# A change to a kernel

A Trainium2 kernel in raw Bass. Each change is traced through the code before it is run; then its result is given, and at the end why.

## The inputs

From the reference program:

~~~python
D_MODEL = 1024
BATCH = 1
SEQ = 512
DEPTH = 2
DEC_BATCH = 1
DEC_SEQ = 64
PAST_LEN = 1024
CHUNK = 64
HEAD_DIM = 64
A_HEADS = 4
A_WIDTH = A_HEADS * HEAD_DIM
A_BAND_CHUNKS = 8
A_WINDOW = A_BAND_CHUNKS * CHUNK
REL_MAX = 128
REL_SIZE = REL_MAX + CHUNK
B_HEADS = 8
B_WIDTH = B_HEADS * HEAD_DIM
Q_BLOCK = 128
C_GROUPS = 4
C_GROUP_W = 64
C_WIDTH = C_GROUPS * C_GROUP_W
C_CHUNK = 128
N_BRANCH = 3
P_TOTAL = 3 * A_WIDTH + 3 * B_WIDTH + B_HEADS + 2 * C_WIDTH + N_BRANCH * D_MODEL
D_FF = 2752
FFN_RES = 0.5
N_MOD = 9
RMS_EPS = 1e-6
NEG_INF = -1e30
FORGET_BIAS_INIT = 3.0
kernel_name = "hybrid_streaming_encoder_step"
_drawn_inputs = setup_inputs
def setup_inputs(seed: int = 0) -> dict:
    key = jax.random.key(seed)
    ks = jax.random.split(key, 26)
    def nrm(k, shape, s=1.0):
        return jax.random.normal(k, shape, jnp.float32) * s
    a_rows = min(A_WINDOW, PAST_LEN)
    return {
        "x_prompt": nrm(ks[0], (BATCH, SEQ, D_MODEL)),
        "x_sample": nrm(ks[1], (DEC_BATCH, DEC_SEQ, D_MODEL)),
        "c_prompt": nrm(ks[2], (BATCH, D_MODEL)),
        "c_sample": nrm(ks[3], (DEC_BATCH, D_MODEL)),
        "cache_a_k": nrm(ks[4], (DEPTH, DEC_BATCH, a_rows, A_HEADS, HEAD_DIM)),
        "cache_a_v": nrm(ks[5], (DEPTH, DEC_BATCH, a_rows, A_HEADS, HEAD_DIM)),
        "cache_b_k": nrm(ks[6], (DEPTH, DEC_BATCH, PAST_LEN, B_HEADS, HEAD_DIM)),
        "cache_b_v": nrm(ks[7], (DEPTH, DEC_BATCH, PAST_LEN, B_HEADS, HEAD_DIM)),
        "cache_b_logf": jax.nn.log_sigmoid(FORGET_BIAS_INIT + nrm(ks[8], (DEPTH, DEC_BATCH, PAST_LEN, B_HEADS))),
        "w_ada": nrm(ks[9], (DEPTH, D_MODEL, N_MOD * D_MODEL), 0.5 * D_MODEL ** -0.5),
        "b_ada": nrm(ks[10], (DEPTH, N_MOD * D_MODEL), 0.02),
        "norm_g": 1.0 + nrm(ks[11], (DEPTH, 6, D_MODEL), 0.01),
        "ffn_w1": nrm(ks[12], (DEPTH, 2, D_MODEL, 2 * D_FF), D_MODEL ** -0.5),
        "ffn_w2": nrm(ks[13], (DEPTH, 2, D_FF, D_MODEL), D_FF ** -0.5),
        "w_in": nrm(ks[14], (DEPTH, D_MODEL, P_TOTAL), D_MODEL ** -0.5),
        "b_forget": FORGET_BIAS_INIT + nrm(ks[15], (DEPTH, B_HEADS), 0.1),
        "b_gate": nrm(ks[16], (DEPTH, N_BRANCH * D_MODEL), 0.02),
        "a_rel_bias": nrm(ks[17], (DEPTH, A_HEADS, REL_SIZE), 0.5),
        "c_vnorm_g": 1.0 + nrm(ks[18], (DEPTH, C_WIDTH), 0.01),
        "c_spatial_w": nrm(ks[19], (DEPTH, C_GROUPS, C_CHUNK, C_CHUNK), C_CHUNK ** -0.5),
        "c_spatial_b": 1.0 + nrm(ks[20], (DEPTH, C_GROUPS, C_CHUNK), 0.1),
        "w_br_a": nrm(ks[21], (DEPTH, A_WIDTH, D_MODEL), A_WIDTH ** -0.5),
        "w_br_b": nrm(ks[22], (DEPTH, B_WIDTH, D_MODEL), B_WIDTH ** -0.5),
        "w_br_c": nrm(ks[23], (DEPTH, C_WIDTH, D_MODEL), C_WIDTH ** -0.5),
        "w_out": nrm(ks[24], (DEPTH, D_MODEL, D_MODEL), D_MODEL ** -0.5),
    }
def setup_inputs(seed=0):
    import zlib
    import numpy as np
    out = dict(_drawn_inputs(seed))
    spreads = {}
    factors = {'cache_b_logf': 46.388,
     'norm_g': 5.156,
     'b_gate': 8.0,
     'a_rel_bias': 3.011,
     'c_vnorm_g': 22.884,
     'cache_b_v': 3.444,
     'b_forget': 4.128}
    for name, (base, spread) in spreads.items():
        noise = np.random.default_rng([zlib.crc32(name.encode()), seed]).standard_normal(out[name].shape)
        drawn = base * np.exp(spread * noise) if base else spread * noise
        out[name] = jnp.asarray(drawn.astype(out[name].dtype))
    for name, factor in factors.items():
        out[name] = (out[name] * factor).astype(out[name].dtype)
    return out
~~~

## The kernel

This version passes the check below. Parts that the changes do not touch are left out, as marked.

~~~python
import numpy as np
import concourse.bass as bass
from concourse import mybir
F32 = mybir.dt.float32
F32R = mybir.dt.float32r
ACT = mybir.ActivationFunctionType
ALU = mybir.AluOpType
AXX = mybir.AxisListType.X
P = 128
D_MODEL = 1024
SEQ = 512
DEC = 64
TOK = SEQ + DEC
HALF = TOK // 2
DEPTH = 2
# ... lines 16 to 18 left out
A_HEADS, B_HEADS = 4, 8
# ... lines 20 to 23 left out
KD = D_MODEL // P
KF = -(-D_FF // P)
N_MOD = 9
N_ADA = N_MOD * KD
NT = 5
# ... lines 29 to 34 left out
NSEG = B_PAIRS * SEGS_B + A_PAIRS * SEGS_A
PROBS = 3
STRIP = 640
EST, VAR, R1, R2, S2 = range(5)
# ... lines 39 to 50 left out
N_MODS = DEPTH * N_MOD
# ... lines 52 to 55 left out
    at, base = [0] * (len(counts[0]) - 1), {}
    for name, *n in counts:
        base[name] = tuple(at)
        at = [x + y for x, y in zip(at, n)]
    return base, tuple(at)
CHUNK_AT, (CHUNK_N,) = running(CHUNKS)
GROUP_AT, GROUP_N = running(GROUPS)
# ... lines 63 to 79 left out
N_PIECES = sum(len(x) for x in PIECES)
# ... lines 81 to 83 left out
def pieces(j, b=None):
    want = BOTH if b is None else (b,)
    return [p for p, (_, halves) in enumerate(PIECES[j]) if halves == want]
def last_piece(j, b):
    return PIECE_AT[j] + pieces(j, b)[-1]
def columns(halves):
    return slice(halves[0] * HALF, (halves[-1] + 1) * HALF)
def spans(halves):
    all_spans = [(0, 0, slice(0, HALF)), (1, 0, slice(HALF, SEQ)), (1, 1, slice(SEQ, TOK))]
    return [s for s in all_spans if s[0] in halves]
# ... lines 94 to 97 left out
class Signal:
    def __init__(self, nc, name, per_layer, slots=0, step=1):
        self.sem = nc.alloc_semaphore(name)
        self.per_layer, self.slots, self.step = per_layer, slots, step
    def done(self, l, n):
        return (l * self.per_layer + n + 1) * self.step + self.slots
    def free(self, l, n):
        return l * self.per_layer + n + 1
# ... lines 106 to 121 left out
def build_program(nc, ins, outs):
    arena = [(nc.sbuf_base + 31) // 32 * 32]
    def sb(name, shape, dt=F32, at=None):
        n = int(np.prod(shape[1:])) * 4
        if at is None:
            at = arena[0]
            arena[0] += (n + 31) // 32 * 32
        assert at + n <= nc.sbuf_usable_end, (name, at + n, nc.sbuf_usable_end)
        return nc.alloc_sbuf_tensor_at(name, shape, dt, offset=at)
    h = sb("h", [P, KD, TOK])
    x_at = arena[0]
    x_hi = sb("x_hi", [P, KD, TOK], F32R)
    xl_at = arena[0]
    x_lo = sb("x_lo", [P, KD, TOK], F32R)
    z = sb("z", [P, KD, TOK], at=x_at)
    acc_y = sb("acc_y", [P, TOK], at=xl_at)
    acc_x = sb("acc_x", [P, TOK], at=xl_at + TOK * 4)
    acc_z = sb("acc_z", [P, TOK], at=xl_at + 2 * TOK * 4)
    acc_h = sb("acc_h", [P, TOK], at=xl_at + 3 * TOK * 4)
    sq = sb("sq", [P, 2, TOK], at=xl_at + 4 * TOK * 4)
    z2 = sb("z2", [P, TOK], at=xl_at + 6 * TOK * 4)
    hz = sb("hz", [P, TOK], at=xl_at + 7 * TOK * 4)
    w_hi = sb("w_hi", [P, SLOTS, CHUNK_COLS], F32R)
    w_at = arena[0]
    w_lo = sb("w_lo", [P, SLOTS, CHUNK_COLS], F32R)
    w_in = sb("w_raw", [P, SLOTS, CHUNK_COLS], at=w_at)
    ada_w = sb("ada_w", [P, 2, 4 * ADA_COLS])
    ada_sum = sb("ada_sum", [P, ADA_COLS])
    const = sb("const", [P, NCONST, P])
    cond_s = sb("cond_silu", [P, KD, 32])
    eps_t = sb("eps", [P, 1])
    ada_all = sb("ada_all", [P, DEPTH * N_ADA, 2])
    mods = sb("mods", [P, N_MOD, KD, 2])
    norm_g = sb("norm_g", [P, DEPTH, 6, KD])
    pre_scale = sb("pre_scale", [P, 3, KD, 2])
    post_gate = sb("post_gate", [P, 3, KD, 2])
    b_gate = sb("b_gate", [P, DEPTH, 3, KD])
    f_query = sb("f_query", [P, NT, B_HEADS])
    c_stat = sb("c_stat", [P, 3, NT])
    row = sb("row", [P, 4, PROBS])
    big = arena[0]
    hid_hi = sb("hid_hi", [P, KF, TOK], F32R, at=big)
    hid_lo = sb("hid_lo", [P, KF, TOK], F32R, at=big + KF * TOK * 4)
# ... lines 165 to 173 stand in the diff
    o_lo = sb("o_lo", [P, KD, TOK], F32R, at=big + KD * TOK * 4)
    att = big + 2 * KD * TOK * 4
    m_hi = sb("m_hi", [P, KD, TOK], F32R, at=att)
    m_lo = sb("m_lo", [P, KD, TOK], F32R, at=att + KD * TOK * 4)
    sig = sb("sig", [P, 3, TOK], at=att + 2 * KD * TOK * 4)
    msum = sb("msum", [P, TOK], at=att + (2 * KD + 3) * TOK * 4)
    mtmp = sb("mtmp", [P, TOK], at=att + (2 * KD + 4) * TOK * 4)
    SC = PAST + DEC
    at = [att]
    def sa(name, shape, keep=True):
        t = sb(name, shape, at=at[0])
        if keep:
            at[0] += int(np.prod(shape[1:])) * 4
        return t
    f_rows = sa("f_rows", [B_HEADS, SEQ + SC], keep=False)
    prob = sa("prob", [P, PROBS, SC])
    prob_t = sa("prob_t", [P, 2, TOK])
    sp_at = at[0]
    decay_s = sa("decay_s", [P, 2, SC])
    decay_p = sa("decay_p", [P, 2, SEQ])
    strip = sb("strip", [P, 2, STRIP], at=sp_at)
    v_tok_c = sb("v_tok_c", [P, NT, 256], at=sp_at)
    w_mix = sb("w_mix", [P, C_GROUPS, P], at=sp_at + NT * 1024)
    c_gain = sb("c_gain", [P, 256], at=sp_at + NT * 1024 + 2048)
    c_bias = sb("c_bias", [P, 2, P], at=sp_at + NT * 1024 + 3072)
    fx = sb("fx", [P, 6, NT, B_HEADS], at=sp_at + NT * 1024 + 4096)
    cache_k = sa("cache_k", [P, PAST])
    cache_v = sa("cache_v", [P, 8, P])
    q_st = sa("q_stage", [P, TOK])
    k_st = sa("k_stage", [P, TOK])
    v_st = sa("v_stage", [P, TOK])
    nxt = sa("next", [P, 3, TOK])
    v_tok = sa("v_tok", [P, NT, P])
    o_tok = sa("o_tok", [P, NT, P])
    c_mix = sa("c_mix", [P, 2, TOK])
# ... lines 209 to 227 left out
    S = lambda *a, **k: Signal(nc, *a, **k)
    raw_full = [S(f"raw_full{s}", 0, step=16) for s in range(SLOTS)]
    hi_ready = S("hi_ready", 0)
    lo_ready = S("lo_ready", 0)
    chunk_done = S("chunk_done", 0)
    acc_free = [S(f"acc_free{s}", GROUP_N[s], 1) for s in (0, 1)]
    first_full = [S(f"first_full{s}", 0, step=16) for s in range(2 * FIRST_MODS)]
    ada_full = [S(f"ada_full{s}", 0, step=16) for s in (0, 1)]
    ada_used = S("ada_used", 0)
    ada_copied = S("ada_copied", 0)
    ada_turned = S("ada_turned", 0)
    ada_added = S("ada_added", 0)
    f2_done = S("f2_done", 0)
    alt_sil = S("alt_sil", 2)
    alt_hid = S("alt_hid", 2)
    prod_hi = S("prod_hi", 2 * KF + KD)
    prod_lo = S("prod_lo", 2 * KF + KD)
    hid_ready = S("hid_ready", 2 * KF)
    merged = S("merged", KD)
    start_sq = S("start_sq", 0)
    start_added = S("start_added", 0, 2)
    start_stat = S("start_stat", 0)
    start_est = S("start_est", 0)
    post_ready = S("post_ready", 3)
    y_half = S("y_half", N_HALVES)
    sq_ready = S("sq_ready", N_PIECES)
    z_ready = S("z_ready", N_PIECES)
    y_added = S("y_added", N_PIECES, 2)
    z_added = S("z_added", N_PIECES, 1)
    x_added = S("x_added", N_PIECES)
    h_summed = S("h_summed", 3)
    sum_h_ready = S("sum_h_ready", 3)
    sum_y_ready = S("sum_y_ready", 6)
    sum_z_ready = S("sum_z_ready", 6)
    sum_x_ready = S("sum_x_ready", 6)
    est_ready = S("est_ready", 12)
    r1_ready = S("r1_ready", 6)
# ... lines 265 to 272 stand in the diff
    small_in = S("small_in", 0, step=16)
    roll_out = S("roll_out", 2, step=16)
    mix_in = S("mix_in", 6, step=16)
    cond_ready = S("cond_ready", 1)
    eps_ready = S("eps_ready", 1)
    nxt_full = S("nxt_full", 3)
    logits_turned = S("logits_turned", 1)
    f_neg = S("f_neg", 1)
    f_exp = S("f_exp", 1)
    f_sums_in = S("f_sums_in", 1)
    f_sums = S("f_sums", 1)
    f_rows_ready = S("f_rows_ready", 1)
    vc_turned = S("vc_turned", 1)
    vc_copied = S("vc_copied", 1)
    vc_ready = S("vc_ready", 1)
    mixed = S("mixed", 1)
    mix_ready = S("mix_ready", 1)
    strip_in = S("strip_in", A_PAIRS, step=16)
    ck_in = S("ck_in", NP - 1, step=16)
    cv_in = S("cv_in", NP - 1, step=16)
    first_ck_in = S("first_ck_in", 1, step=16)
    first_cv_in = S("first_cv_in", 1, step=16)
    decay_s_in = S("decay_s_in", B_PAIRS, step=16)
    decay_p_in = S("decay_p_in", B_PAIRS, step=16)
    rows_out = S("rows_out", 1, step=16)
    q_staged = S("q_staged", NP)
    k_staged = S("k_staged", NP)
    v_staged = S("v_staged", NP)
    v_turned = S("v_turned", NP)
    v_ready = S("v_ready", NP)
    scores_ready = S("scores_ready", NSEG)
    scores_taken = S("scores_taken", NSEG, 2)
    shift_ready = S("shift_ready", NP * UNITS)
    exp_ready = S("exp_ready", NP * UNITS)
    inv_ready = S("inv_ready", NP * UNITS)
    prob_turned = S("prob_turned", NP * UNITS, PROBS)
    prob_t_ready = S("prob_t_ready", NP * UNITS, 1)
    o_summed = S("o_summed", NP * UNITS, 2)
    o_taken = S("o_taken", NP * UNITS, 1)
    o_turned = S("o_turned", NP)
    o_high = S("o_high", KD)
    o_ready = S("o_ready", KD, 1)
    oc_made = S("oc_made", 2)
    branch_done = S("branch_done", 2 * KD)
    out_kv = S("out_kv", 2 * NP, step=16)
    kv_free = S("kv_free", NP, 1)
    out_small = S("out_small", 2, step=16)
# ... lines 320 to 325 stand in the diff
    block_ctx = nc.Block()
    block = block_ctx.__enter__()
    @block.sync
    def _(sp):
        sp.dma_start(cond[:, :, :], ins["cond"]).then_inc(cond_in.sem, 16)
        sp.dma_start(h[:, :, :], ins["x"]).then_inc(h_in.sem, 16)
        for name, dst in (("const", const[:, :, :]), ("b_ada", ada_all[:, :, :])):
            sp.dma_start(dst, ins[name]).then_inc(start_in.sem, 16)
        def first_ada(m):
            for half in (0, 1):
                n0 = m * KD + half * KD // 2
                sp.dma_start(ada_first[:, n0:n0 + KD // 2, :], ins["ada"][n0:n0 + KD // 2, :, :]
                             .rearrange("t p n -> p t n")).then_inc(first_full[2 * m + half].sem, 16)
        def row_of(name, index):
            return ins[name][index:index + 1, :, :].rearrange("a p n -> (a p) n")
        def mixer_inputs(l):
            sp.dma_start(w_mix[:, :, :].rearrange("p g n -> p (g n)"), row_of("c_spatial", l)).then_inc(mix_in.sem, 16)
            sp.dma_start(cache_f[:, :, :].rearrange("p t h -> p (t h)"), row_of("cache_f", l)).then_inc(mix_in.sem, 16)
            sp.dma_start(b_forget[:, :], row_of("b_forget", l)).then_inc(mix_in.sem, 16)
            sp.dma_start(c_gain[:, :], row_of("c_gain", l)).then_inc(mix_in.sem, 16)
            sp.dma_start(c_bias[:, :, :].rearrange("p t n -> p (t n)"), row_of("c_bias", l)).then_inc(mix_in.sem, 16)
            sp.dma_start(mask[:, :, :], ins["mask"]).then_inc(mix_in.sem, 16)
            sp.dma_start(cache_k[:, :], row_of("ck_b", l * B_PAIRS)).then_inc(first_ck_in.sem, 16)
            sp.dma_start(cache_v[:, :, :].rearrange("p t n -> p (t n)"), row_of("cv_b", l * B_PAIRS)
                         ).then_inc(first_cv_in.sem, 16)
        def load(l, ph, i, src, index):
            c = chunk(l, ph, i)
            if c >= SLOTS:
                sp.wait_ge(chunk_done.sem, chunk_done.done(0, c - SLOTS))
            sp.dma_start(w_in[:, c % SLOTS, :], src[index:index + 1, :, :].rearrange("a p n -> p (a n)")
                         ).then_inc(raw_full[c % SLOTS].sem, 16)
        first_ada(0)
        for l in range(DEPTH):
            for i in range(2 * KF):
                load(l, "f1a", i, ins["f1"], l * 4 * KF + i)
# ... lines 361 to 384 left out
        for b in BOTH:
            for k in (0, KD // 2):
                sp.wait_ge(h_ready.sem, h_ready.done(DEPTH - 1, x_index(2, b, k + KD // 2 - 1)))
                sp.dma_start(outs["h"][:, k:k + KD // 2, columns((b,))], h[:, k:k + KD // 2, columns((b,))]
                             ).then_inc(out_h.sem, 16)
    @block.tensor
    def _(pe):
        credits(pe, [prob_turned, o_summed, start_added])
# ... lines 393 to 403 left out
        def pair_free(l, ph, p, i):
            pe.wait_ge(acc_free[p].sem, acc_free[p].free(l, GROUP_AT[ph][p] + i))
# ... lines 406 to 414 left out
        def split_half(out, c, t, k, hi, lo, b, first, last):
            s, cols = c % SLOTS, columns((b,))
# ... lines 417 to 420 left out
        def add_columns(out, acc, b):
            return mm(out, const[:, ONES, :], acc[:, columns((b,))], start=True, stop=True)
        def sum_of_y(l, j, b):
            pe.wait_ge(y_added.sem, y_added.done(l, last_piece(j, b)))
            add_columns(sum_y[b], acc_y, b).then_inc(sum_y_ready.sem, 1)
        def sums_of_z(l, j, b):
            if is_last(l, j):
                return
            pe.wait_ge(z_added.sem, z_added.done(l, last_piece(j, b)))
# ... lines 430 to 444 left out
        def first_group(l, ph, n, lock, rest):
# ... lines 446 to 453 left out
            for k in range(KD):
                pe.wait_ge(x_ready.sem, x_ready.done(l, x_index(n, 0, k)))
                for s in lock:
                    split_half(pair[s], chunk(l, ph, s), k, k, x_hi, x_lo, 0, k == 0, k == KD - 1)
                if k == 1 and boundary:
                    sums_of_z(*j, 1)
            for s in rest:
                chunk_ready(chunk(l, ph, s))
                for k in range(KD):
                    split_half(pair[s], chunk(l, ph, s), k, k, x_hi, x_lo, 0, k == 0, k == KD - 1)
            for group in ((0, 1), *((s,) for s in (*lock[2:], *rest))):
                for k in range(KD):
                    if group == (0, 1):
                        pe.wait_ge(x_ready.sem, x_ready.done(l, x_index(n, 1, k)))
                    for s in group:
                        r = split_half(pair[s], chunk(l, ph, s), k, k, x_hi, x_lo, 1, k == 0, k == KD - 1)
                        if k == KD - 1:
                            r.then_inc(chunk_done.sem, 1)
        def start_squares():
            for k in range(KD):
                pe.wait_ge(start_sq.sem, start_sq.done(0, k))
                for b in BOTH:
                    r = mm(pair[2][:, b, :], const[:, ONES, :], sq[:, k % 2, columns((b,))],
# ... lines 477 to 504 left out
        def ffn(l, ab, n):
            ph = "f1" + ab
            first_group(l, ph, n, (0, 1, 2), (3,))
            for i in range(2, KF):
                for p in (0, 1):
                    whole_chunk(l, ph, 2 * i + p, p, i - 1, x_hi, x_lo)
# ... lines 511 to 569 left out
        def project_tile(l, T, j):
# ... lines 571 to 575 left out
            r = split_tile(pair[p], c, k, x_hi[:, k, :], x_lo[:, k, :], k == 0, k == KD - 1)
            if k == KD - 1:
                r.then_inc(chunk_done.sem, 1)
        def project_u(l, j0, j1):
            for j in range(j0, min(j1, 2 * KD)):
# ... lines 581 to 585 left out
                r = split_tile(pair[s], c, k, x_hi[:, k, :], x_lo[:, k, :], k == 0, k == KD - 1)
# ... lines 587 to 596 left out
        def triple(l, T, following):
            def part(j0, j1):
# ... lines 599 to 603 left out
            return projected(WORK, part)
# ... lines 605 to 654 left out
        def stage(l, st, cached, seg0, work):
            base = st * UNITS
            def scores(u):
                hh, i, m, nk, _, segs = unit_shape(u, cached)
                rows, s0 = slice(hh * HD, hh * HD + HD), first_segment(u, cached)
                q = q_st[rows, i * P:i * P + m]
                for e, (c0, c1) in enumerate(segs):
                    pe.wait_ge(scores_taken.sem, scores_taken.free(l, seg0 + s0 + e))
# ... lines 663 to 671 left out
            def turn(u):
                hh, i, m, nk, nb, _ = unit_shape(u, cached)
                n = base + u
                pe.wait_ge(exp_ready.sem, exp_ready.done(l, n))
                pe.wait_ge(prob_t_ready.sem, prob_t_ready.free(l, n))
                if nb > 8:
                    pe.wait_ge(o_taken.sem, o_taken.free(l, n))
# ... lines 679 to 683 left out
            def weigh(u):
                hh, i, m, nk, nb, _ = unit_shape(u, cached)
                n, cols = base + u, slice(hh * HD, hh * HD + HD)
                pe.wait_ge(prob_t_ready.sem, prob_t_ready.done(l, n))
                pe.wait_ge(o_taken.sem, o_taken.free(l, n))
# ... lines 689 to 710 left out
            pe.wait_ge(o_ready.sem, o_ready.free(l, st))
# ... lines 712 to 730 left out
        def merge(l):
            for m in range(KD):
                whole_chunk(l, "gate", 4 * m, 0, 3 * m, x_hi, x_lo)
                whole_chunk(l, "gate", 4 * m + 1, 1, 3 * m, x_hi, x_lo)
                whole_chunk(l, "gate", 4 * m + 2, 0, 3 * m + 1, x_hi, x_lo)
                c = chunk(l, "gate", 4 * m + 3)
                chunk_ready(c)
                if m == 0:
                    pe.wait_ge(o_ready.sem, o_ready.done(l, KD - 1))
# ... lines 740 to 766 left out
    def _(act):
        credits(act, [prob_t_ready, o_taken, acc_free[0]])
        A, copy = nc.scalar.activation, nc.scalar.copy
# ... lines 770 to 779 left out
        def ffn_up(l, ab):
# ... lines 781 to 783 left out
            for i in range(KF):
                chunk_over(l, ph, 2 * i)
                A(two(sil[:, i, :]), pair[2 if i == 1 else 0], ACT.Silu
                  ).then_inc(alt_sil.sem if i == 1 else acc_free[0].sem, 1)
                if i:
                    split_hi()
                act.wait_ge(hid_ready.sem, hid_ready.done(l, mine + i))
                copy(hid_hi[:, i, :], hid[:, i, :]).then_inc(prod_hi.sem, 1)
                if i:
                    split_hi()
        def evict(l, j, p):
            o, halves = PIECES[j][p]
            n, cols = PIECE_AT[j] + p, columns(halves)
            act.wait_ge(y_added.sem, y_added.free(l, n))
            if halves == BOTH:
                A(two(sq[:, n % 2, :]), pair[o % 2], ACT.Square).then_inc(sq_ready.sem, 1)
            else:
                A(sq[:, n % 2, cols], pair[o % 2][:, halves[0], :], ACT.Square).then_inc(sq_ready.sem, 1)
            for b, g, part in spans(halves):
                r = A(z[:, o, part], pair[o % 2][:, b, part.start - b * HALF:part.stop - b * HALF], ACT.Identity,
                      scale=post_gate[:, j, o, g:g + 1])
            if 1 in halves:
                r.then_inc(acc_free[o % 2].sem, 1)
            act.drain()
            if is_last(l, j):
                act.sem_inc(z_ready.sem, 1)
            else:
                act.wait_ge(z_added.sem, z_added.free(l, n))
                A(z2[:, cols], z[:, o, cols], ACT.Square).then_inc(z_ready.sem, 1)
        def estimate(l, j, b, post):
            cols = columns((b,))
            if post:
                act.wait_ge(sum_y_ready.sem, sum_y_ready.done(l, 2 * j + b))
                A(rms[:, EST, cols], sum_y[b], ACT.Ln, scale=1.0 / D_MODEL, bias=eps_t[:, 0:1])
            else:
                act.wait_ge(s2_ready.sem, s2_ready.done(l, 2 * j + b))
                A(rms[:, EST, cols], rms[:, S2, cols], ACT.Ln, scale=1.0 / D_MODEL, bias=eps_t[:, 0:1])
# ... lines 821 to 834 stand in the diff
            for p in pieces(j):
                done(p)
                evict(l, j, p)
        def boundary(l, j, done):
            for b in BOTH:
                for p in pieces(j, b):
                    done(b, PIECES[j][p][0])
                    evict(l, j, p)
                if b == 0:
                    estimate(l, j, 0, True)
                    if not is_last(l, j):
                        split_hi()
                        estimate(l, j, 0, False)
            if is_last(l, j):
                estimate(l, j, 1, True)
                return
            nl, n = (l, j + 1) if j < 2 else (l + 1, 0)
            for k in range(KD):
                make_x(nl, n, 0, k)
                if k == 1:
                    estimate(l, j, 1, True)
                if k == 3 or k == 7:
                    split_hi()
                if k == 5:
                    estimate(l, j, 1, False)
            for k in range(KD):
                make_x(nl, n, 1, k)
        def ffn_down(l, ab, j):
            ph = "f2" + ab
            def over(o):
                if f2_tiles(o)[-1] % CHUNK_TILES == CHUNK_TILES - 1:
                    chunk_over(l, ph, f2_tiles(o)[-1] // CHUNK_TILES)
                else:
                    act.wait_ge(f2_done.sem, f2_count(l, ab, o))
            def full(o):
                for _ in range(f2_chunks_begun(o)):
# ... lines 871 to 894 left out
        def start_estimate():
            for k in range(KD):
                act.wait_ge(start_added.sem, start_added.free(0, k))
                A(sq[:, k % 2, :], h[:, k, :], ACT.Square).then_inc(start_sq.sem, 1)
            act.preload_act_table_set("natural_log_exp_and_others")
            act.wait_ge(start_stat.sem, start_stat.done(0, 0))
            A(two(rms[:, EST, :]), pair[2], ACT.Ln, scale=1.0 / D_MODEL, bias=eps_t[:, 0:1])
            act.drain()
            A(rms[:, EST, :], rms[:, EST, :], ACT.Exp, scale=-0.5).then_inc(start_est.sem, 1)
        def before_pairs(l):
            chunk_over(l, "tri", 0)
            copy(two(nxt[:, 0, :]), pair[0]).then_inc(acc_free[0].sem, 1)
# ... lines 907 to 913 left out
            A(fx[:, 2, :, :], fx[:, 1, :, :], ACT.Exp).then_inc(f_exp.sem, 1)
            act.wait_ge(vc_turned.sem, vc_turned.done(l, 0))
            for t in range(NT):
                m = P if t < 4 else DEC
                src = ps[0:m, 5 + t // 2, (t % 2) * 256:(t % 2) * 256 + 256]
                A(v_tok_c[0:m, t, :], src, ACT.Square, accum_out=c_stat[0:m, 0, t:t + 1])
# ... lines 920 to 925 left out
            A(c_stat[:, 1, :], c_stat[:, 0, :], ACT.Sqrt, scale=1.0 / 256, bias=eps_t[:, 0:1]
# ... lines 927 to 940 left out
        def take_q(l, T):
            chunk_over(l, "tri", 3 * T)
            nc.scalar.mul(two(nxt[:, 0, :]), pair[0], HD ** -0.5).then_inc(acc_free[0].sem, 1)
        def take_v(l, T):
            chunk_over(l, "tri", 3 * T + 2)
            act.wait_ge(kv_free.sem, kv_free.free(l, T - 1))
            copy(two(v_st[:, :]), pair[0]).then_inc(acc_free[0].sem, 1)
# ... lines 948 to 951 left out
        def stage(l, st, cached, o_tile, last):
# ... lines 953 to 957 left out
            def expo(u):
                hh, i, m, nk, nb, _ = unit_shape(u, cached)
                p = u % PROBS
                act.wait_ge(shift_ready.sem, shift_ready.done(l, base + u))
                A(prob[0:m, p, 0:nk], prob[0:m, p, 0:nk], ACT.Exp, bias=row[0:m, 1, p:p + 1],
                  accum_out=row[0:m, 2, p:p + 1]).then_inc(exp_ready.sem, 1)
            def take_turned(u):
                hh, i, m, nk, nb, _ = unit_shape(u, cached)
                n = base + u
                act.wait_ge(prob_turned.sem, prob_turned.done(l, n))
                act.wait_ge(o_summed.sem, o_summed.free(l, n))
                part = nk % P
                full = nb - 1 if part else nb
                r = copy(prob_t[:, u % 2, 0:full * m], turned[:, 0:full * m])
                if part:
                    src = turned[0:part, full * m:nb * m] if full < 8 else att_out[0:part, 256:256 + m]
                    r = copy(prob_t[0:part, u % 2, full * m:nb * m], src)
                r.then_inc(prob_t_ready.sem, 1)
            def take_o(u):
                hh, i, m, nk, nb, _ = unit_shape(u, cached)
# ... lines 978 to 980 left out
                A(o_tok[0:m, i, hh * HD:hh * HD + HD], att_out[0:m, 0:HD], ACT.Copy,
                  scale=row[0:m, 3, u % PROBS:u % PROBS + 1]).then_inc(o_taken.sem, 1)
# ... lines 983 to 1000 left out
        def merge(l):
            act.preload_act_table(ACT.Sigmoid)
            for m in range(KD):
                g0, g1 = GROUP_AT["gate"]
                for br, (s, used, group) in enumerate(((0, 1, g1 + 3 * m - 2), (1, 0, g0 + 3 * m - 1),
                                                       (0, 1, g1 + 3 * m - 1))):
                    split_hi()
                    chunk_over(l, "gate", 4 * m + br)
                    act.wait_ge(acc_free[used].sem, acc_free[used].done(l, group))
                    A(two(sig[:, br, :]), pair[s], ACT.Sigmoid, bias=b_gate[:, l, br, m:m + 1]
                      ).then_inc(acc_free[s].sem, 1)
                split_hi()
                act.wait_ge(merged.sem, merged.done(l, m))
                copy(m_hi[:, m, :], msum[:, :]).then_inc(prod_hi.sem, 1)
        act.wait_ge(cond_in.sem, cond_in.done(0, 0))
        act.wait_ge(eps_ready.sem, eps_ready.done(0, 0))
        A(cond_s[:, :, 0:2], cond[:, :, :], ACT.Silu).then_inc(cond_ready.sem, 1)
        act.wait_ge(h_in.sem, h_in.done(0, 0))
        start_estimate()
        for _ in range(LOOKAHEAD):
            split_hi()
        act.wait_ge(small_in.sem, small_in.done(0, 1))
        for b in BOTH:
            for k in range(KD):
                make_x(0, 0, b, k)
                if b == 0 and k in (3, 7):
                    split_hi()
        for l in range(DEPTH):
            ffn_up(l, "a")
            ffn_down(l, "a", 0)
            before_pairs(l)
            for b in range(B_PAIRS):
                stage(l, b, PAST, b + A_PAIRS, True)
            stage(l, B_PAIRS, A_WIN, 0, True)
            stage(l, B_PAIRS + 1, A_WIN, 1, False)
            for c in (0, 1):
                act.wait_ge(oc_made.sem, oc_made.done(l, c))
                copy(o_hi[:, NP + c, :], nxt[:, c, :]).then_inc(o_high.sem, 1)
            act.wait_ge(kv_free.sem, kv_free.done(l, NP - 1))
            merge(l)
            out_down(l)
            ffn_up(l, "b")
# ... lines 1043 to 1049 stand in the diff
            c = begun[0]
            if c == TOTAL:
                return
            begun[0] += 1
            s = c % SLOTS
            dve.wait_ge(hi_ready.sem, hi_ready.done(0, c))
            V.tensor_tensor(w_lo[:, s, :], w_in[:, s, :], w_hi[:, s, :], ALU.subtract).then_inc(lo_ready.sem, 1)
        def ffn_up(l, ab):
            ph, at = "f1" + ab, (0 if ab == "a" else KF + KD)
            mine = 0 if ab == "a" else KF
            for i in range(KF):
                if i:
                    split_lo()
                if i == 1:
                    dve.wait_ge(alt_sil.sem, alt_sil.done(l, ab == "b"))
                else:
                    dve.wait_ge(acc_free[0].sem, acc_free[0].done(l, GROUP_AT[ph][0] + i - (i > 1)))
                dve.wait_ge(chunk_done.sem, chunk_done.done(0, chunk(l, ph, 2 * i + 1)))
                V.tensor_tensor(two(hid[:, i, :]), two(sil[:, i, :]), pair[3 if i == 1 else 1], ALU.mult
                                ).then_inc(alt_hid.sem if i == 1 else acc_free[1].sem, 1)
                dve.drain()
                dve.sem_inc(hid_ready.sem, 1)
                dve.wait_ge(prod_hi.sem, prod_hi.done(l, at + i))
                V.tensor_tensor(hid_lo[:, i, :], hid[:, i, :], hid_hi[:, i, :], ALU.subtract
                                ).then_inc(prod_lo.sem, 1)
                if i:
                    split_lo()
                if i > 1:
                    ada_finish(l, ab, i - 2)
        def add_y(l, j, p):
            o, halves = PIECES[j][p]
            n, cols = PIECE_AT[j] + p, columns(halves)
            dve.wait_ge(sq_ready.sem, sq_ready.done(l, n))
            if o == 0:
                V.tensor_copy(acc_y[:, cols], sq[:, n % 2, cols]).then_inc(y_added.sem, 1)
            else:
                dve.wait_ge(y_added.sem, y_added.done(l, n - 1))
                V.tensor_tensor(acc_y[:, cols], acc_y[:, cols], sq[:, n % 2, cols], ALU.add).then_inc(y_added.sem, 1)
        def add_z(l, j, p):
# ... lines 1089 to 1091 left out
            n, cols = PIECE_AT[j] + p, columns(halves)
            dve.wait_ge(z_ready.sem, z_ready.done(l, n))
            if o == 0:
                V.tensor_copy(acc_z[:, cols], z2[:, cols]).then_inc(z_added.sem, 1)
            else:
                dve.wait_ge(z_added.sem, z_added.done(l, n - 1))
                V.tensor_tensor(acc_z[:, cols], acc_z[:, cols], z2[:, cols], ALU.add).then_inc(z_added.sem, 1)
# ... lines 1099 to 1108 left out
            for p in pieces(j):
                begin(p)
                add_y(l, j, p)
                add_z(l, j, p)
                if p == after_h:
                    keep_sum_of_h(l, j)
        def newton(out, total, cols):
            est, var = rms[:, EST, cols], rms[:, VAR, cols]
            V.scalar_tensor_tensor(out=var, in0=est, scalar=-0.5 / D_MODEL, in1=est, op0=ALU.mult, op1=ALU.mult)
            dve.drain()
            V.scalar_tensor_tensor(out=var, in0=total, scalar=D_MODEL * EPS, in1=var, op0=ALU.add, op1=ALU.mult)
            dve.drain()
            return V.scalar_tensor_tensor(out=rms[:, out, cols], in0=var, scalar=1.5, in1=est,
                                          op0=ALU.add, op1=ALU.mult)
        def post_rms(l, j, b):
            dve.wait_ge(est_ready.sem, est_ready.done(l, 4 * j + (b if is_last(l, j) else 2 * b)))
            newton(R1, sum_y[b], columns((b,))).then_inc(r1_ready.sem, 1)
        def new_square(l, j, b):
            cols = columns((b,))
            r1, t = rms[:, R1, cols], rms[:, VAR, cols]
            dve.drain()
            dve.wait_ge(sum_z_ready.sem, sum_z_ready.done(l, 2 * j + b))
            V.tensor_tensor(t, r1, sum_z[b], ALU.mult)
            dve.drain()
            dve.wait_ge(sum_x_ready.sem, sum_x_ready.done(l, 2 * j + b))
            V.scalar_tensor_tensor(out=t, in0=sum_x[b], scalar=2.0, in1=t, op0=ALU.mult, op1=ALU.add)
            dve.drain()
            V.tensor_tensor(t, t, r1, ALU.mult)
            dve.drain()
            V.tensor_tensor(t, t, acc_h[:, cols], ALU.add)
            dve.drain()
            V.tensor_scalar(rms[:, S2, cols], t, 0.0, None, ALU.max).then_inc(s2_ready.sem, 1)
        def pre_rms(l, j, b):
            cols = columns((b,))
            dve.wait_ge(est_ready.sem, est_ready.done(l, 4 * j + 2 * b + 1))
# ... lines 1144 to 1157 stand in the diff
                add_z(l, j, p)
            post_rms(l, j, 0)
            if is_last(l, j):
                for p in pieces(j, 1):
                    add_y(l, j, p)
                post_rms(l, j, 1)
                return
            nl, n = (l, j + 1) if j < 2 else (l + 1, 0)
            def h_tile(b):
                return lambda k: dve.wait_ge(h_ready.sem, h_ready.done(l, x_index(j, b, k)))
            new_square(l, j, 0)
            split_lo()
            pre_rms(l, j, 0)
            for k in range(KD):
                normed(nl, n, 0, k, h_tile(0))
                if k == 0:
                    for p in pieces(j, 1):
                        add_y(l, j, p)
                        add_z(l, j, p)
                else:
                    x_low(nl, n, 0, k - 1)
                if k == 3:
                    post_rms(l, j, 1)
                    new_square(l, j, 1)
                if k == 5:
                    split_lo()
                if k == 7:
                    pre_rms(l, j, 1)
            x_low(nl, n, 0, KD - 1)
            split_lo()
            for k in range(KD):
                normed(nl, n, 1, k, h_tile(1))
                if k:
                    x_low(nl, n, 1, k - 1)
            x_low(nl, n, 1, KD - 1)
        def ffn_down(l, ab, j):
            def begin(o):
                for _ in range(f2_chunks_begun(o)):
# ... lines 1196 to 1208 left out
        def start_rms():
            dve.wait_ge(start_est.sem, start_est.done(0, 0))
            est, var = two(rms[:, EST, :]), two(rms[:, VAR, :])
            V.scalar_tensor_tensor(out=var, in0=est, scalar=-0.5 / D_MODEL, in1=est, op0=ALU.mult, op1=ALU.mult)
            dve.drain()
            V.scalar_tensor_tensor(out=var, in0=pair[2], scalar=D_MODEL * EPS, in1=var, op0=ALU.add, op1=ALU.mult)
            dve.drain()
            V.scalar_tensor_tensor(out=two(rms[:, R2, :]), in0=var, scalar=1.5, in1=est, op0=ALU.add, op1=ALU.mult)
# ... lines 1217 to 1220 left out
        def ada_add(m, src):
            dve.wait_ge(ada_turned.sem, ada_turned.done(0, m))
            mine = ada_all[:, m * KD:(m + 1) * KD, :].rearrange("p (j q) g -> p j q g", q=2)
            V.tensor_tensor(mine, src.rearrange("p (q j x) -> p j q x", q=2, j=4)[:, :, :, 0:2], mine, ALU.add
# ... lines 1225 to 1231 left out
        def modulation(l, j, g):
            return ada_all[:, (l * N_MOD + j) * KD:(l * N_MOD + j + 1) * KD, g]
        def fold_pre(l, n):
            for g in (0, 1):
                V.scalar_tensor_tensor(out=pre_scale[:, n, :, g], in0=modulation(l, 3 * n + 1, g), scalar=1.0,
                                       in1=norm_g[:, l, 2 * n, :], op0=ALU.add, op1=ALU.mult)
            dve.drain()
        def fold_post(l, n):
            for g in (0, 1):
                V.scalar_tensor_tensor(out=post_gate[:, n, :, g], in0=modulation(l, 3 * n + 2, g),
                                       scalar=1.0 if n == 1 else 0.5,
                                       in1=norm_g[:, l, 2 * n + 1, :], op0=ALU.mult, op1=ALU.mult)
            dve.drain()
        def forget(l):
# ... lines 1246 to 1252 left out
            bias = b_forget[:, :].rearrange("p (a h) -> p a h", a=1).to_broadcast((P, NT, B_HEADS))
            x, na, e, z, z2, pl = (fx[:, k, :, :] for k in range(6))
            V.tensor_tensor(x, x, bias, ALU.add)
            dve.drain()
            V.tensor_scalar(z, x, -1.0, None, ALU.mult)
# ... lines 1258 to 1260 left out
            V.tensor_scalar(z2, e, 2.0, None, ALU.add)
# ... lines 1262 to 1264 left out
            V.tensor_tensor(z, e, z2, ALU.mult)
            dve.drain()
            V.tensor_tensor(z2, z, z, ALU.mult)
            dve.drain()
            V.tensor_scalar(pl, z2, 1.0 / 17, None, ALU.mult)
            for odd in (15, 13, 11, 9, 7, 5, 3):
                dve.drain()
                V.scalar_tensor_tensor(out=pl, in0=pl, scalar=1.0 / odd, in1=z2, op0=ALU.add, op1=ALU.mult)
            dve.drain()
            V.scalar_tensor_tensor(out=pl, in0=pl, scalar=1.0, in1=z, op0=ALU.add, op1=ALU.mult)
            V.tensor_scalar(x, x, 0.0, None, ALU.min)
            dve.drain()
            V.scalar_tensor_tensor(out=logf[:, :, :], in0=pl, scalar=-2.0, in1=x, op0=ALU.mult, op1=ALU.add)
# ... lines 1278 to 1280 left out
            for t in range(2, 4):
                dve.drain()
                V.tensor_tensor(earlier_f[:, t, :], earlier_f[:, t - 1, :], logf[:, t - 1, :], ALU.add)
            for t in range(5, -1, -1):
                dve.drain()
                r = V.tensor_tensor(later_f[:, t, :], later_f[:, t + 1, :], cache_f[:, t + 1, :], ALU.add)
            r.then_inc(f_sums_in.sem, 1)
        def before_pairs(l):
            dve.wait_ge(chunk_done.sem, chunk_done.done(0, chunk(l, "tri", 1)))
            V.tensor_copy(two(nxt[:, 1, :]), pair[1]).then_inc(acc_free[1].sem, 1)
# ... lines 1291 to 1295 left out
            V.tensor_tensor(w_mix[:, :, :], w_mix[:, :, :], mask, ALU.mult)
# ... lines 1297 to 1299 left out
            for t in range(NT):
                m = P if t < 4 else DEC
                r = V.scalar_tensor_tensor(out=v_tok_c[0:m, t, :], in0=v_tok_c[0:m, t, :],
                                           scalar=c_stat[0:m, 2, t:t + 1], in1=c_gain[0:m, :],
                                           op0=ALU.mult, op1=ALU.mult)
# ... lines 1305 to 1309 left out
            for T in (0, 1):
                V.tensor_tensor(c_mix[:, T, 0:SEQ].rearrange("p (t n) -> p t n", t=4),
                                ps[:, 5 + T, :].rearrange("p (t n) -> p t n", t=4),
                                c_bias[:, T:T + 1, :].to_broadcast((P, 4, P)), ALU.add)
                r = V.tensor_tensor(c_mix[:, T, SEQ:TOK], ps[:, 7, T * DEC:(T + 1) * DEC], c_bias[:, T, 0:DEC],
                                    ALU.add)
# ... lines 1316 to 1318 left out
        def take_k(l, T):
            dve.wait_ge(chunk_done.sem, chunk_done.done(0, chunk(l, "tri", 3 * T + 1)))
            V.tensor_copy(two(nxt[:, 1, :]), pair[1]).then_inc(acc_free[1].sem, 1)
            dve.drain()
        def stage_k(l, st):
            dve.wait_ge(o_summed.sem, o_summed.done(l, st * UNITS - 1))
            dve.wait_ge(kv_free.sem, kv_free.free(l, st))
            V.tensor_copy(k_st[:, :], nxt[:, 1, :]).then_inc(k_staged.sem, 1)
        def stage(l, st, cached, seg0, o_tile, last):
            base = st * UNITS
            is_b = cached == PAST
            def logits(u):
# ... lines 1331 to 1338 left out
                for e, (c0, c1) in enumerate(segs):
                    out, bank = prob[0:m, p, c0:c1], score[(s0 + e) % 2][0:m, 0:c1 - c0]
                    dve.wait_ge(scores_ready.sem, scores_ready.done(l, seg0 + s0 + e))
                    if is_b:
                        d = (decay_p if i < 4 else decay_s)[0:m, hh, c0:c1]
                        V.scalar_tensor_tensor(out=out, in0=d, scalar=f_query[0:m, i, st * 2 + hh:st * 2 + hh + 1],
                                               in1=bank, op0=ALU.add, op1=ALU.add).then_inc(scores_taken.sem, 1)
                    else:
                        c = c0 + (512 - P * i if i < 4 else 0)
                        V.tensor_tensor(out, bank, strip[0:m, hh, c:c + c1 - c0], ALU.add
                                        ).then_inc(scores_taken.sem, 1)
                dve.drain()
                if is_b:
                    diag = prob[0:m, p, nk - m:nk]
                    V.tensor_tensor(diag, diag, mask[0:m, CAUSAL, 0:m], ALU.add)
# ... lines 1354 to 1356 left out
                V.tensor_scalar(row[0:m, 1, p:p + 1], row[0:m, 0, p:p + 1], -1.0, None, ALU.mult
# ... lines 1358 to 1376 left out
            for bank, cols in ((score[0], slice(0, SEQ)), (score[1][:, 0:DEC], slice(SEQ, TOK))):
                o = [t[:, o_tile, cols] for t in (o_hi, o_lo)]
                r = V.tensor_tensor(o[1], bank, o[0], ALU.subtract)
            r.then_inc(o_ready.sem, 1)
        def merge(l):
            for m in range(KD):
                g0, g1 = GROUP_AT["gate"]
                for _ in range(4):
                    split_lo()
                dve.wait_ge(acc_free[0].sem, acc_free[0].done(l, g0 + 3 * m))
# ... lines 1387 to 1389 left out
                V.tensor_tensor(two(msum[:, :]), two(sig[:, 0, :]), pair[1], ALU.mult).then_inc(acc_free[1].sem, 1)
                dve.wait_ge(acc_free[1].sem, acc_free[1].done(l, g1 + 3 * m))
                dve.wait_ge(branch_done.sem, branch_done.done(l, 2 * m + 1))
                V.tensor_tensor(two(mtmp[:, :]), two(sig[:, 1, :]), pair[0], ALU.mult).then_inc(acc_free[0].sem, 1)
                dve.drain()
                V.tensor_tensor(msum[:, :], msum[:, :], mtmp[:, :], ALU.add)
                dve.drain()
                dve.wait_ge(acc_free[0].sem, acc_free[0].done(l, g0 + 3 * m + 1))
                dve.wait_ge(chunk_done.sem, chunk_done.done(0, chunk(l, "gate", 4 * m + 3)))
                V.tensor_tensor(two(mtmp[:, :]), two(sig[:, 2, :]), pair[1], ALU.mult).then_inc(acc_free[1].sem, 1)
                dve.drain()
                V.tensor_tensor(msum[:, :], msum[:, :], mtmp[:, :], ALU.add).then_inc(merged.sem, 1)
                dve.wait_ge(prod_hi.sem, prod_hi.done(l, KF + m))
                V.tensor_tensor(m_lo[:, m, :], msum[:, :], m_hi[:, m, :], ALU.subtract).then_inc(prod_lo.sem, 1)
# ... lines 1404 to 1409 left out
        for _ in range(LOOKAHEAD):
# ... lines 1411 to 1427 left out
        for l in range(DEPTH):
# ... lines 1429 to 1436 left out
            for c in (0, 1):
                dve.wait_ge(chunk_done.sem, chunk_done.done(0, chunk(l, "uc", c)))
                V.tensor_tensor(two(nxt[:, c, :]), two(c_mix[:, c, :]), pair[c], ALU.mult
                                ).then_inc(acc_free[c].sem, 1)
            dve.drain()
            dve.sem_inc(oc_made.sem, 2)
            for c in (0, 1):
                dve.wait_ge(o_high.sem, o_high.done(l, NP + c))
                V.tensor_tensor(o_lo[:, NP + c, :], nxt[:, c, :], o_hi[:, NP + c, :], ALU.subtract
                                ).then_inc(o_ready.sem, 1)
# ... lines 1447 to 1452 left out
    def _(pool):
# ... lines 1454 to 1464 left out
        def square_of_h(l, j, dead):
# ... lines 1466 to 1468 left out
            T.tensor_tensor(acc_h[:, :], h[:, 0, :], h[:, 0, :], ALU.mult)
            for k in range(1, KD):
                T.tensor_tensor(hz[:, :], h[:, k, :], h[:, k, :], ALU.mult)
                pool.drain()
                r = T.tensor_tensor(acc_h[:, :], acc_h[:, :], hz[:, :], ALU.add)
                pool.drain()
            r.then_inc(h_summed.sem, 1)
        def add_x(l, j, p):
# ... lines 1477 to 1479 left out
            n, cols = PIECE_AT[j] + p, columns(halves)
            pool.wait_ge(z_ready.sem, z_ready.done(l, n))
            if o == 0:
                T.tensor_tensor(acc_x[:, cols], z[:, o, cols], h[:, o, cols], ALU.mult).then_inc(x_added.sem, 1)
            else:
                pool.wait_ge(x_added.sem, x_added.done(l, n - 1))
                T.tensor_tensor(hz[:, cols], z[:, o, cols], h[:, o, cols], ALU.mult)
                pool.drain()
                T.tensor_tensor(acc_x[:, cols], acc_x[:, cols], hz[:, cols], ALU.add).then_inc(x_added.sem, 1)
        def new_h(l, j, b, k):
            cols = columns((b,))
            T.tensor_tensor(z[:, k, cols], z[:, k, cols], rms[:, R1, cols], ALU.mult)
            pool.drain()
            T.tensor_tensor(h[:, k, cols], h[:, k, cols], z[:, k, cols], ALU.add).then_inc(h_ready.sem, 1)
# ... lines 1494 to 1588 left out
    n, rows, cols = w.shape
# ... lines 1590 to 1592 left out
def layout(v):
# ... lines 1594 to 1600 left out
    ada = f["w_ada"].reshape(DEPTH, KD, P, N_MOD, D_MODEL).transpose(0, 3, 1, 2, 4)
# ... lines 1602 to 1620 left out
    for first, heads in ((3 * A_HEADS * HD, B_HEADS), (0, A_HEADS)):
        for pr in range(heads // 2):
            triples += [column_tile(first + part * heads * HD + pr * P) for part in range(3)]
# ... lines 1624 to 1668 left out
    def sample(t, heads, before=None):
# ... lines 1670 to 1679 left out
~~~

## The check

Each version is built for the chip and then run in the instruction-level simulator with its race detector on. The run must end, and the outputs must be finite and agree with the reference within bounds. A version can fail by a data race, a semaphore race, a deadlock, NaN or inf, wrong values, a read of memory that it has not written, or a refusal by the build. The simulator fills memory that was never written with NaN and refuses most reads of bytes that still belong to an earlier tile.

## Change 1, to the kernel above

~~~diff
--- before.py
+++ after.py
@@ -165,9 +165,8 @@
     sil = sb("sil", [P, KF, TOK], at=big)
     hid = sb("hid", [P, KF, TOK], at=big + KF * TOK * 4)
     rms = sb("rms", [P, 5, TOK], at=big)
-    nt = sb("norm_t", [P, 2, TOK], at=big + 5 * TOK * 4)
-    nx = sb("norm_x", [P, 2, TOK], at=big + 7 * TOK * 4)
-    first_at = big + 9 * TOK * 4
+    nt = sb("norm_t", [P, 3, TOK], at=big + 5 * TOK * 4)
+    first_at = big + 8 * TOK * 4
     ada_first = sb("ada_first", [P, FIRST_MODS * KD, 4 * ADA_COLS], at=first_at)
     cond = sb("cond", [P, KD, 2], at=first_at + FIRST_MODS * KD * 4 * ADA_COLS * 4)
     o_hi = sb("o_hi", [P, KD, TOK], F32R, at=big)
@@ -265,8 +264,8 @@
     s2_ready = S("s2_ready", 6)
     h_ready = S("h_ready", 6 * KD)
     t_ready = S("t_ready", 6 * KD)
-    nx_ready = S("nx_ready", 6 * KD)
-    x_ready = S("x_ready", 6 * KD, 2)
+    x_high = S("x_high", 6 * KD)
+    x_ready = S("x_ready", 6 * KD)
     cond_in = S("cond_in", 0, step=16)
     h_in = S("h_in", 0, step=16)
     start_in = S("start_in", 0, step=16)
@@ -320,6 +319,8 @@
     out_h = S("out_h", 0, step=16)
     def x_index(n, b, k):
         return (n * 2 + b) * KD + k
+    def shift(l, n, k, g):
+        return ada_all[:, (l * N_MOD + 3 * n) * KD + k, g:g + 1]
     def credits(eng, signals):
         for s in signals:
             eng.sem_inc(s.sem, s.slots)
@@ -821,14 +822,11 @@
             act.drain()
             A(rms[:, EST, cols], rms[:, EST, cols], ACT.Exp, scale=-0.5).then_inc(est_ready.sem, 1)
         def make_x(l, n, b, k):
-            i, p = x_index(n, b, k), k % 2
+            i, p = x_index(n, b, k), k % 3
             act.wait_ge(t_ready.sem, t_ready.done(l, i))
-            act.wait_ge(x_ready.sem, x_ready.free(l, i))
             for _, g, part in spans((b,)):
-                shift, scale = ada_all[:, (l * N_MOD + 3 * n) * KD + k, g:g + 1], pre_scale[:, n, k, g:g + 1]
-                A(nx[:, p, part], nt[:, p, part], ACT.Identity, bias=shift, scale=scale)
-                r = A(x_hi[:, k, part], nt[:, p, part], ACT.Identity, bias=shift, scale=scale)
-            r.then_inc(nx_ready.sem, 1)
+                r = A(x_hi[:, k, part], nt[:, p, part], ACT.Identity, bias=shift(l, n, k, g))
+            r.then_inc(x_high.sem, 1)
         def full_tiles(l, j, done):
             act.preload_act_table_set("natural_log_exp_and_others")
             act.wait_ge(post_ready.sem, post_ready.done(l, j))
@@ -1043,7 +1041,7 @@
             ffn_down(l, "b", 2)
     @block.vector
     def _(dve):
-        credits(dve, [acc_free[1], y_added, z_added, x_ready, scores_taken, o_ready])
+        credits(dve, [acc_free[1], y_added, z_added, scores_taken, o_ready])
         V = nc.vector
         begun = [0]
         def split_lo():
@@ -1144,14 +1142,20 @@
             newton(R2, rms[:, S2, cols], cols)
             dve.drain()
         def normed(l, n, b, k, h_tile):
-            cols = columns((b,))
             h_tile(k)
-            V.tensor_tensor(nt[:, k % 2, cols], h[:, k, cols], rms[:, R2, cols], ALU.mult).then_inc(t_ready.sem, 1)
+            if k > 2:
+                dve.wait_ge(x_ready.sem, x_ready.done(l, x_index(n, b, k - 3)))
+            for _, g, part in spans((b,)):
+                r = V.scalar_tensor_tensor(out=nt[:, k % 3, part], in0=h[:, k, part],
+                                           scalar=pre_scale[:, n, k, g:g + 1], in1=rms[:, R2, part],
+                                           op0=ALU.mult, op1=ALU.mult)
+            r.then_inc(t_ready.sem, 1)
         def x_low(l, n, b, k):
-            cols = columns((b,))
-            dve.wait_ge(nx_ready.sem, nx_ready.done(l, x_index(n, b, k)))
-            V.tensor_tensor(x_lo[:, k, cols], nx[:, k % 2, cols], x_hi[:, k, cols], ALU.subtract
-                            ).then_inc(x_ready.sem, 1)
+            dve.wait_ge(x_high.sem, x_high.done(l, x_index(n, b, k)))
+            for _, g, part in spans((b,)):
+                r = V.scalar_tensor_tensor(out=x_lo[:, k, part], in0=nt[:, k % 3, part], scalar=shift(l, n, k, g),
+                                           in1=x_hi[:, k, part], op0=ALU.add, op1=ALU.subtract)
+            r.then_inc(x_ready.sem, 1)
         def boundary(l, j):
             for p in pieces(j, 0):
                 add_y(l, j, p)
~~~

### Trace

1. Hunks in order.
 - Layout: `nt` grows from 2 to 3 tiles, `nx` goes, `first_at` moves from tile 9 to tile 8 of `big`, and `ada_first` and `cond` follow.
 - Signals: `nx_ready` is replaced by `x_high`; `x_ready` loses its 2 slots.
 - New helper `shift(l, n, k, g)`, a [P,1] column of `ada_all`.
 - `make_x`: slot `k % 3`, the wait on `x_ready.free` removed, one ACTIVATE per span with bias only, increment `x_high`.
 - Vector `credits`: `x_ready` removed.
 - `normed`: a wait for k > 2, then nt = (h * pre_scale) * R2 per span. `x_low`: x_lo = (nt + shift) - x_hi per span.

2. Layout. One tile is TOK*4 = 576*4 = 2304 bytes, a multiple of 32. `rms` takes tiles 0..4 of `big`, `nt` takes 5, 6, 7, and `ada_first` starts at 8. These three no longer leave a gap and do not overlap. Total space shrinks by one tile in the start region, so no limit is approached.

3. Does any old reader of `nx` remain? The printed uses were in `make_x` and `x_low`, both rewritten. The start block on the vector engine is left out, but it lies outside the diff and the signatures `normed(l, n, b, k, h_tile)` and `x_low(l, n, b, k)` are kept.

4. Values of `x_ready`. `done` was i+1+2 with 2 credits; it is now i+1 with none. The slot count and the credit are removed together, so `pe.wait_ge(x_ready.sem, x_ready.done(l, x_index(n, 0, k)))` still means that x_low i has finished. Layer 1 begins at 48+1, after 6*KD = 48 increments of layer 0. One increment per (n, b, k) is kept, since `r.then_inc` stands outside the span loop.

5. Arithmetic. Old x = (h*R2)*scale + shift; new nt = (h*scale)*R2, and x = nt + shift. ACT computes the bias in one fp32 multiply-add with scale 1, so it equals the vector add before rounding to F32R. `op0=ALU.add, op1=ALU.subtract` gives (nt + shift) - x_hi, the right sign. Spans for b=1 are 288..512 with g=1's first index 0, and 512..576 with g=1, as in the old `make_x`. Only rounding changes.

6. Operand legality. `pre_scale[:, n, k, g:g+1]` and `shift(...)` are [P,1] fp32 SBUF scalars; `h`, `rms`, `nt`, `x_hi` are SBUF tensors starting at partition 0, so no pair of inputs lies in different quadrants. `x_hi` as in1 and F32R `x_lo` as output already appear in the old subtraction. `fold_pre` and `newton` use the same instruction on the same engine.

7. Slot reuse in `nt`. First trips, b=0: normed(0), (1), (2) write slots 0, 1, 2 with no wait. normed(3) writes slot 0 after `x_ready.done(..., 0)`. That increment follows x_low(0), which itself waited `x_high` for tile 0, so both ACT's read and the vector read of slot 0 are over. Middle: normed(5) writes slot 2 after x_low(2). Last: normed(7) writes slot 1 after x_low(4).

8. What about k = 0..2 of b=1, unguarded while slots 2, 0, 1 were last used by k=5, 6, 7 of b=0? `cols` differ: b=0 uses columns 0..287, b=1 uses 288..575, so the bytes are disjoint. For the next boundary, the vector engine has passed the `x_high` wait of each earlier tile in its own program, and all ACT reads precede that. Its own earlier reads are ahead in a strict FIFO.

9. Can the new wait block for ever? In `boundary`, x_low(k-1) is issued in trip k, so x_low(k-3) is issued in trip k-2, before normed(k). At trip 3, x_low(2) needs make_x(2), which on ACT follows `estimate(l, j, 1, True)`; that needs `sum_y_ready`, fed by the add_y calls of trip 0. Then post_rms and new_square feed `s2_ready`, which ACT needs only after make_x(5). The cycle is open. In the unprinted start block, the old two-slot `nt` and the old `x_ready.free` wait already required x_low(k-2) to be issued by trip k.

10. Two vector instructions per span pair with the increment on the second: does ACT's wait cover the first write (columns 288..511)? The Trainium skill's VectorE page says that after every op the next does not start until the pipe has emptied, and its PSUM page calls the queue strict FIFO. The warning there about stale same-engine reads concerns a dependent next op; the consumers here wait on a semaphore fired by the second instruction's completion. The two spans do not depend on each other, and the o_lo loop before `r.then_inc(o_ready.sem, 1)` uses the same form.

11. Removed `x_ready.free` in `make_x`. It protected `nx` from reuse before x_low(i-2); `nx` is gone. Did it also protect x_hi? Those bytes alias `z`: the pool's `new_h` finishes with `z[:, k]` before incrementing `h_ready`, `normed` waits through `h_tile`, and `t_ready` passes that to ACT. The older x_hi readers are separated by a whole phase, with `chunk_done` in between.

12. New vector reads of `pre_scale` and `ada_all`. ACT formerly read both after only `t_ready` and `x_ready` from the vector engine, so their vector-engine writers must already precede the first normed in that engine's program; `fold_pre` ends with `dve.drain()`. The exact calls are in lines left out. x_low reads `shift` later still, after an ACT round trip, which closes the same-engine read-after-write.

13. Aliases of `nt` tile 7, formerly `nx` slot 0. Earlier occupant: `hid_hi[:, 7]`, read by PE for half 0. normed runs after post_rms and pre_rms, whose `est_ready` follows PE's sum over all half-0 pieces; tiles 5 and 6 are covered the same way. Later occupant: `sil[:, 7]`, written by ACT after `chunk_over`. PE reached `chunk_done` only after waiting `x_ready` for all eight b=1 tiles, so the last x_low reads of `nt` are finished. For the mixer, `o_hi[:, 5..7]` is written after projections that depend on the same x.

14. `ada_first` one tile lower: `sil[:, 8]` now meets its start rather than `sil[:, 9]`. Module 0, the shift, lies there; it is consumed before the first t_ready, far ahead of ffn_up trip 8.

15. Forecast. No fault stands. The riskiest new access is the vector overwrite of a three-slot `nt` tile that ACT reads, closed by `dve.wait_ge(x_ready.sem, x_ready.done(l, x_index(n, b, k - 3)))` together with the `x_high` wait in `x_low`. Residual doubt rests on the unprinted start block. The version is expected to pass.

Verdict before the run: it passes the check (chance of passing: 91 in 100).

### Result

The version passed the check. It also gave the right result on a Trainium2 chip.

## Why change 1 passed

A near version failed with a data race:

~~~text
RaceCondition: Single-core race (core 0)
WRITE(norm_t_82) without proper synchronization with prior op READ(norm_t_82) which is DVE instruction #18, but this WRITE is only synchronized with DVE instructions through #16.
[cut]
~~~

From that version to this one:

~~~diff
--- before.py
+++ after.py
@@ -166,6 +166,6 @@
     hid = sb("hid", [P, KF, TOK], at=big + KF * TOK * 4)
     rms = sb("rms", [P, 5, TOK], at=big)
-    nt = sb("norm_t", [P, 2, TOK], at=big + 5 * TOK * 4)
-    first_at = big + 7 * TOK * 4
+    nt = sb("norm_t", [P, 3, TOK], at=big + 5 * TOK * 4)
+    first_at = big + 8 * TOK * 4
     ada_first = sb("ada_first", [P, FIRST_MODS * KD, 4 * ADA_COLS], at=first_at)
     cond = sb("cond", [P, KD, 2], at=first_at + FIRST_MODS * KD * 4 * ADA_COLS * 4)
@@ -823,5 +823,5 @@
             A(rms[:, EST, cols], rms[:, EST, cols], ACT.Exp, scale=-0.5).then_inc(est_ready.sem, 1)
         def make_x(l, n, b, k):
-            i, p = x_index(n, b, k), k % 2
+            i, p = x_index(n, b, k), k % 3
             act.wait_ge(t_ready.sem, t_ready.done(l, i))
             for _, g, part in spans((b,)):
@@ -1144,6 +1144,8 @@
         def normed(l, n, b, k, h_tile):
             h_tile(k)
+            if k > 2:
+                dve.wait_ge(x_ready.sem, x_ready.done(l, x_index(n, b, k - 3)))
             for _, g, part in spans((b,)):
-                r = V.scalar_tensor_tensor(out=nt[:, k % 2, part], in0=h[:, k, part],
+                r = V.scalar_tensor_tensor(out=nt[:, k % 3, part], in0=h[:, k, part],
                                            scalar=pre_scale[:, n, k, g:g + 1], in1=rms[:, R2, part],
                                            op0=ALU.mult, op1=ALU.mult)
@@ -1152,5 +1154,5 @@
             dve.wait_ge(x_high.sem, x_high.done(l, x_index(n, b, k)))
             for _, g, part in spans((b,)):
-                r = V.scalar_tensor_tensor(out=x_lo[:, k, part], in0=nt[:, k % 2, part], scalar=shift(l, n, k, g),
+                r = V.scalar_tensor_tensor(out=x_lo[:, k, part], in0=nt[:, k % 3, part], scalar=shift(l, n, k, g),
                                            in1=x_hi[:, k, part], op0=ALU.add, op1=ALU.subtract)
             r.then_inc(x_ready.sem, 1)
~~~

The easiest place to break was the reuse of an `nt` slot. The change made `nt` an operand of `x_low`, so the vector engine now reads tiles that it later overwrites in `normed`.

With two slots, `boundary` issues normed(0), normed(1), x_low(0), normed(2). normed(2) writes slot 0 directly after x_low(0) reads it. The `x_high` wait in x_low(0) shows that ACT finished and that normed(0) completed, but says nothing of x_low(0) itself.

The near version's message names a `norm_t_82` write and an earlier DVE read, instruction #18, with synchronization only through #16. The message does not name the functions, but in the printed code only `normed` writes `nt`, and on the vector engine only `x_low` reads it. Numbers this low come before the first `boundary`, which follows all trips of `ffn_up`, so the pair lies in the start sequence, whose lines are left out; #16 and #18 fit normed(0) and x_low(0) in the order above. The deciding rule comes from the message: queue order does not count as ordering a write after a read between two compute instructions of the vector engine.

The passing version has `dve.wait_ge(x_ready.sem, x_ready.done(l, x_index(n, b, k - 3)))`. normed(3) is the first to reuse slot 0, and it waits for the increment of x_low(0). The third slot makes this wait cheap: x_low(k-3) is issued two trips earlier.

In the kernel before the change, ACT wrote `nx`, and `x_ready.free` ordered that write after `x_low`; the vector engine never read `nt`.

The trace in hindsight. Step 7 decided it: normed(3) follows x_low(0) by the new wait, and the slots recount correctly.

False steps:
- Step 8, "Its own earlier reads are ahead in a strict FIFO": the message refuses exactly that as ordering. Across boundaries, the cover is waits such as `chunk_done`, which PE raises after waiting `x_ready`.
- Step 10, "the next does not start until the pipe has emptied": the VectorE page adds that a next op that is not held starts earlier.
- Step 5, "288..512 with g=1's first index 0": that span carries g=0.

Steps 3, 9, 12 and 14 lean on left-out start lines. The simulator pass settles those doubts in the simulator; the chip's right result agrees. The near version on a chip: not run.

To carry over. When a change makes an engine read a rotating buffer that the same engine later overwrites, check that a semaphore wait or an explicit drain orders each overwrite after that read's completion, since the checker does not take queue order for it.
